# A change to a kernel

A Trainium2 kernel in Tile for eight cores. Each change is traced through the code before it is run; then its result is given, and at the end why.

## The inputs

From the reference program:

~~~python
D_MODEL = 1024
BATCH = 1
SEQ = 1024
DEPTH = 2
GRID_W = 64
HEAD_DIM = 64
BLOCK = 128
A_HEADS = 8
A_KV = 2
B_HEADS = 8
B_KV = 2
WINDOW = 128
C_HEADS = 16
NA_ROWS = 8
NA_COLS = 16
MEM_LEN = 256
M_HEADS = 4
M_HEAD_DIM = 128
MEM_W = M_HEADS * M_HEAD_DIM
REL_BUCKETS = 32
REL_MAX_DIST = 128
ROPE_THETA = 10000.0
EPS = 1e-6
MIX_EVEN = A_HEADS * HEAD_DIM + B_HEADS * HEAD_DIM + MEM_W
MIX_ODD = C_HEADS * HEAD_DIM + MEM_W
SPLIT_EVEN = [A_HEADS * HEAD_DIM, A_KV * HEAD_DIM, A_KV * HEAD_DIM,
              B_HEADS * HEAD_DIM, B_KV * HEAD_DIM, B_KV * HEAD_DIM,
              MEM_W, MIX_EVEN]
SPLIT_ODD = [C_HEADS * HEAD_DIM, C_HEADS * HEAD_DIM, C_HEADS * HEAD_DIM,
             MEM_W, MIX_ODD]
IN_EVEN = sum(SPLIT_EVEN)
IN_ODD = sum(SPLIT_ODD)
N_EVEN = (DEPTH + 1) // 2
N_ODD = DEPTH // 2
kernel_name = "hybrid_grid_encoder_block"
_drawn_inputs = setup_float32
def setup_float32(seed: int = 0) -> dict:
    key = jax.random.key(0)
    ks = jax.random.split(key, 16)
    f32 = jnp.float32
    nrm = lambda k, shp: jax.random.normal(k, shp, dtype=f32)
    return {
        "x": nrm(ks[0], (BATCH, SEQ, D_MODEL)),
        "mem": nrm(ks[1], (BATCH, MEM_LEN, D_MODEL)),
        "norm_gain": 1.0 + 0.05 * nrm(ks[2], (DEPTH, D_MODEL)),
        "mem_norm_gain": 1.0 + 0.05 * nrm(ks[3], (D_MODEL,)),
        "w_in_even": nrm(ks[4], (N_EVEN, D_MODEL, IN_EVEN)) * D_MODEL ** -0.5,
        "w_out_even": nrm(ks[5], (N_EVEN, MIX_EVEN, D_MODEL)) * MIX_EVEN ** -0.5,
        "q_norm_a": 1.0 + 0.05 * nrm(ks[6], (N_EVEN, HEAD_DIM)),
        "k_norm_a": 1.0 + 0.05 * nrm(ks[7], (N_EVEN, HEAD_DIM)),
        "sink_b": 0.5 * nrm(ks[8], (N_EVEN, B_HEADS)),
        "rel_bias": 0.5 * nrm(ks[9], (REL_BUCKETS, B_HEADS)),
        "w_in_odd": nrm(ks[10], (N_ODD, D_MODEL, IN_ODD)) * D_MODEL ** -0.5,
        "w_out_odd": nrm(ks[11], (N_ODD, MIX_ODD, D_MODEL)) * MIX_ODD ** -0.5,
        "rpb_c": 0.5 * nrm(ks[12], (N_ODD, C_HEADS, 2 * NA_ROWS - 1, 2 * NA_COLS - 1)),
        "w_mem_kv": nrm(ks[13], (DEPTH, D_MODEL, 2 * MEM_W)) * D_MODEL ** -0.5,
        "final_norm_gain": 1.0 + 0.05 * nrm(ks[14], (D_MODEL,)),
    }
def setup_float32(seed=0):
    import zlib
    import numpy as np
    out = dict(_drawn_inputs(seed))
    spreads = {}
    factors = {'norm_gain': 5.645,
     'mem_norm_gain': 8.0,
     'q_norm_a': 8.0,
     'k_norm_a': 8.0,
     'sink_b': 8.0,
     'rel_bias': 3.356}
    for name, (base, spread) in spreads.items():
        noise = np.random.default_rng([zlib.crc32(name.encode()), seed]).standard_normal(out[name].shape)
        drawn = base * np.exp(spread * noise) if base else spread * noise
        out[name] = __import__('jax').numpy.asarray(drawn.astype(out[name].dtype))
    for name, factor in factors.items():
        out[name] = (out[name] * factor).astype(out[name].dtype)
    return out
def setup_inputs():
    return {k: jnp.asarray(v).astype(jnp.bfloat16) for k, v in setup_float32(0).items()}
~~~

## The kernel

This version passes the check below. Parts that the changes do not touch are left out, as marked.

~~~python
from collections import deque
import numpy as np
from concourse import bass, mybir
BF = mybir.dt.bfloat16
F16 = mybir.dt.float16
F32 = mybir.dt.float32
AF = mybir.ActivationFunctionType
ALU = mybir.AluOpType
AX = mybir.AxisListType
EPS = 1e-6
NEG = -1.0e9
GROUPS = [list(range(8))]
# ... lines 13 to 42 left out
    for half in range(2):
# ... lines 44 to 53 left out
def kernel(tc, ins, outs):
# ... lines 55 to 62 left out
    d_id = nc.inline_tensor(np.eye(128, dtype=np.float16), name="ident")
# ... lines 64 to 69 left out
    with ExitStack() as st:
# ... lines 71 to 76 left out
        st.enter_context(tc.manual_schedule(engines={E.PE, E.Activation, E.DVE}))
# ... lines 78 to 82 left out
        def T(shape, dt, name):
            return cp.tile(shape, dt, name=name, tag=shared.get(name, name))
        def W(shape, dt, name, bufs=None, tag=None):
            kw = {} if bufs is None else {"bufs": bufs}
            return wk.tile(shape, dt, name=name, tag=tag or name, **kw)
        def accp():
            return pG.tile([128, 512], F32, name="acc", tag="G")
        def sps():
            return pS.tile([128, 1024], F32, name="S", tag="S")
        def tps():
            return pG.tile([128, 1024], F16, name="PT", tag="G")
        held = []
        def ld(**kw):
            d = nc.sync.dma_start(**kw)
            for b in held:
                after(d, b)
            return d
# ... lines 100 to 107 left out
        xt = T([128, 1024], BF, "xt")
        ld(out=xt[:], in_=ins["x"][0])
        gains = T([1, 4, 1024], BF, "gains")
        ld(out=gains[:, 0:2, :], in_=ins["norm_gain"][:, :].rearrange("(o a) d -> o a d", o=1))
        ident = T([128, 128], F16, "ident")
        ld(out=ident[:], in_=d_id[:])
        wkv = T([128, 8, 512], BF, "wkv")
        ld(out=wkv[:, :, 0:256], in_=we[:, :, 512:768])
        rope = T([128, 128], F32, "rope")
        ld(out=rope[:], in_=d_rope[bass.ds(pid * 128, 128), :])
        gqk = T([128, 2, 64], BF, "gqk")
        ld(out=gqk[:, 1, :], in_=ins["k_norm_a"][0].partition_broadcast(128))
        ld(out=wkv[:, :, 256:512], in_=we[:, :, 1280:1536])
        ld(out=gqk[:, 0, :], in_=ins["q_norm_a"][0].partition_broadcast(128))
        ld(out=gains[:, 2, :], in_=ins["mem_norm_gain"][:].rearrange("(o d) -> o d", o=1))
        ld(out=gains[:, 3, :], in_=ins["final_norm_gain"][:].rearrange("(o d) -> o d", o=1))
        wqa = T([128, 8, 512], BF, "wqa")
        ld(out=wqa[:], in_=we[:, :, 0:512])
        memt = T([128, 2, 1024], BF, "memt")
        ld(out=memt[:], in_=ins["mem"][0].rearrange("(j p) d -> p j d", p=128))
        relb = T([33, 8], BF, "relb")
        nc.vector.memset(relb[32:33, :], 1.0)
        ld(out=relb[0:32, :], in_=ins["rel_bias"][:, :])
        ohb = T([33, 512], BF, "ohb")
        ld(out=ohb[:], in_=d_oh[:])
        wm = T([128, 2, 8, 128], BF, "wm")
# ... lines 134 to 136 left out
        wqb = T([128, 8, 512], BF, "wqb")
        wqm = [T([128, 8, 512], BF, "wqm0")]
# ... lines 139 to 141 left out
        wg0 = T([128, 3, 8, 512], BF, "wg0")
        wout = [T([128, 12, 1024], BF, "wout0")]
        def load_wg(i):
            ld(out=wg0[:, i], in_=we[:, :, 2048 + 512 * i : 2560 + 512 * i])
        def load_wout(l, order=(0, 1, 2)):
            src = ins["w_out_even" if l == 0 else "w_out_odd"][0].rearrange("(k p) n -> p k n", p=128)
            for i in order:
                ld(out=wout[l][:, 4 * i : 4 * i + 4, :], in_=src[:, 4 * i : 4 * i + 4, :])
        ones = T([1, 128], BF, "ones")
        nc.vector.memset(ones[:], 32.0)
        mhalf = T([128, 8], F32, "mhalf")
        nc.gpsimd.memset(mhalf[:], -0.5)
        gb = [T([128, 1024], BF, f"gb{i}") for i in range(4)]
# ... lines 155 to 163 left out
        def rope_gain(dst, gi, sc):
# ... lines 165 to 167 left out
            for a in range(2):
                v = lambda ap: ap.rearrange("p (h a i) -> p h a i", h=2, a=2)
                last = nc.vector.scalar_tensor_tensor(
# ... lines 171 to 178 left out
        def rsqrt_sum(ss, n, width):
            r = W([128, width], F32, f"rt{width}")
            nc.gpsimd.tensor_scalar(r[:], ss, n * EPS, None, op0=ALU.add)
            nc.gpsimd.tensor_tensor(r[:], r[:], mhalf[:, 0:width], op=ALU.pow)
            return r
        def norm_rows(src, gain, dst):
            ss = W([128, 1], F32, "nss")
            junk = W([128, 1024], BF, "njunk", bufs=1)
            nc.scalar.activation(junk[:], src, AF.Square, accum_out=ss[:])
            r = rsqrt_sum(ss[:], 1024, 1)
            for n in range(2):
                c = slice(512 * n, 512 * n + 512)
# ... lines 191 to 210 stand in the diff
                for k in range(4 * n, 4 * n + 4):
                    nc.tensor.transpose(pt[:, 128 * k : 128 * k + 128], src[:, 128 * k : 128 * k + 128], ident[:])
                v = pt[:, 512 * n : 512 * n + 512].rearrange("p (k t) -> p k t", k=4)
                (nc.vector.tensor_copy if n == 0 else nc.scalar.copy)(dst[:, 4 * n : 4 * n + 4], v)
        def proj(hT, w):
# ... lines 216 to 223 left out
        warm = T([128, 512], BF, "warm")
        nc.gpsimd.memset(warm[:], 0.0)
        pw = accp()
        for i in range(4):
            nc.tensor.matmul(pw[:], lhsT=warm[:, 0:128], rhs=warm[:], start=True, stop=True)
        hT0 = T([128, 8, 128], F16, "hT0")
# ... lines 230 to 251 left out
        ps = accp()
# ... lines 253 to 273 left out
        pt = tps()
# ... lines 275 to 286 left out
        def headpair_view(t):
            return t[:].rearrange("p (t g d) -> p g t d", t=4, g=2)
        def transpose4(src, dst):
            pt = tps()
            for j in range(4):
                nc.tensor.transpose(pt[:, 128 * j : 128 * j + 128], src[:, 128 * j : 128 * j + 128], ident[:])
# ... lines 293 to 302 stand in the diff
        nc.vector.tensor_tensor(
# ... lines 304 to 323 stand in the diff
        biasB = T([128, 8, 385], BF, "biasB")
        held.append(hold)
        load_wg(0)
# ... lines 327 to 335 stand in the diff
        load_wg(1)
        load_wout(0, (0, 2, 1))
        nc.gpsimd.tensor_copy(biasB[:, :, 384], sinkb[:])
        nc.gpsimd.tensor_scalar(biasB[:, :, 0:128], biasB[:, :, 0:128], edg[:, 0:1], None, op0=ALU.add)
        nc.gpsimd.tensor_scalar(biasB[:, :, 256:384], biasB[:, :, 256:384], edg[:, 1:2], None, op0=ALU.add)
# ... lines 341 to 348 left out
        ld(out=tdr[:].rearrange("h r c -> (h r) c"), in_=tz[:])
        wgm1 = T([128, 8, 512], BF, "wgm1")
        wqm.append(T([128, 8, 512], BF, "wqm1"))
        ld(out=wqm[1][:], in_=wo_[:, :, 3072:3584])
        ld(out=tdr[:, 4:19, 16:47], in_=ins["rpb_c"][0, bass.ds(pid * 2, 2), :, :])
        ld(out=wgm1[:], in_=wo_[:, :, 4608:5120])
# ... lines 355 to 368 left out
        ld(out=cmask[:], in_=d_cm[:])
# ... lines 370 to 375 left out
        for h in range(2):
            bc = biasC[:, h].rearrange("p u a y b -> p (u a y b)")
            nc.gpsimd.tensor_tensor(bc, bc, cmask[:], op=ALU.add)
        load_qkvg(2)
# ... lines 380 to 439 stand in the diff
                nc.tensor.transpose(d.pt[:, 128 * j : 128 * j + 128], chunk(j), ident[:])
            d.PTs = W([128, 1024], F16, "PTs", bufs=3)
        def pv(dst, PTs, j0, n, vchunk):
            for j in range(n):
                nc.tensor.matmul(
                    dst, lhsT=PTs[:, 128 * (j0 + j) : 128 * (j0 + j) + 128], rhs=vchunk(j),
                    start=(j == 0), stop=(j == n - 1),
                )
        def recip(dn, n):
            rd = W([128, n], F32, f"rd{n}", bufs=4)
            nc.vector.reciprocal(rd[:], dn)
            return rd
        def gated(dst, acc, rd, gate):
# ... lines 453 to 459 stand in the diff
                d.nm = W([128, d.heads], F32, f"nm{d.heads}", bufs=4)
                v = d.S[:].rearrange("p (h k) -> p h k", h=d.heads)[:, :, 0 : d.keys]
                nc.vector.tensor_reduce(d.nm[:], v, axis=AX.X, op=ALU.max, negate=True)
            def ex(d):
                d.dn = W([128, d.heads], F32, f"dn{d.heads}", bufs=4)
# ... lines 465 to 473 left out
            def tr(d):
                transposes(d, d.chunk, sum(d.split) // 128)
            def ev_v(d):
                if d.split[0]:
                    nc.vector.tensor_copy(d.PTs[:, 0 : d.split[0]], d.pt[:, 0 : d.split[0]])
            def ev_s(d):
                a, b = d.split[0], sum(d.split)
                if b > a:
                    nc.scalar.copy(d.PTs[:, a:b], d.pt[:, a:b])
            def pv(d):
                d.acc = accp()
                n = sum(d.split) // 128 // d.heads
                for h in range(d.heads):
                    pv(d.acc[:, d.dv * h : d.dv * h + d.dv], d.PTs, n * h, n, lambda j: d.val(h, j))
            def fin(d):
                rd = recip(d.dn[:], d.heads)
                for h in range(d.heads):
                    y, gate = d.dest(h)
                    gated(y, d.acc[:, d.dv * h : d.dv * h + d.dv], rd[:, h : h + 1], gate)
        y0 = T([128, 1536], F16, "y0")
        gs0 = T([128, 1536], F16, "gs0")
        qbT = T([128, 4, 128], F16, "qbT")
        class ItemA(Item):
            fin_needs = ("gate0",)
            def __init__(d, h):
                d.h, d.g, d.t = h, h // 4, h % 4
            def score(d):
                d.S = sps()
                p = slice(64 * d.g, 64 * d.g + 64)
                for j in range(2):
                    nc.tensor.matmul(
                        d.S[:, 512 * j : 512 * j + 512], lhsT=qaT[p, d.t, :], rhs=every[p, 1 + 4 * j : 5 + 4 * j, 0:128],
                        start=True, stop=True,
                    )
            def val(d, h, j):
                return every[:, 1 + j, 128 + 64 * d.g : 192 + 64 * d.g]
            def dest(d, h):
                c = slice(64 * d.h, 64 * d.h + 64)
                return y0[:, c], gs0[:, c]
# ... lines 513 to 518 stand in the diff
                d.S = sps()
                for g in range(2):
                    p = slice(64 * g, 64 * g + 64)
# ... lines 522 to 532 left out
                return vwin[:, j, 64 * g : 64 * g + 64]
            def dest(d, g):
                o = 512 + 64 * (4 * g + d.t)
# ... lines 536 to 541 stand in the diff
                d.S = sps()
                for h in range(4):
                    nc.tensor.matmul(
                        d.S[:, 256 * h : 256 * h + 256], lhsT=d.qmT[:, h, :],
                        rhs=mall[:, h, 256 * d.l : 256 * d.l + 256], start=True, stop=True,
                    )
            def val(d, h, j):
                return mvs[d.l][:, j, 128 * h : 128 * h + 128]
# ... lines 550 to 673 stand in the diff
        with tc.collective(replica_groups=GROUPS, shared_outs=[hall[:]], sems=1) as cc:
            (recv,) = cc.sems
            cc.remote_dma_broadcast_einops(
                hall[:].rearrange("p r k t -> p r (k t)"), hT1[:].rearrange("p k t -> p (k t)"),
# ... lines 678 to 680 left out
        gsm = T([128, 512], F16, "gsm")
        ym = T([128, 512], F16, "ym")
# ... lines 683 to 693 stand in the diff
        c0s = (0, 8, 24, 32)
        vs = T([128, 4, 4, 128], F16, "vs")
# ... lines 696 to 754 stand in the diff
        class ItemC(Item):
            heads, keys = 2, 384
# ... lines 757 to 764 stand in the diff
                    p = slice(64 * h, 64 * h + 64)
                    nc.tensor.matmul(
                        d.S[:, 512 * h : 512 * h + 384],
                        lhsT=qTc[p, d.half, d.s, :],
# ... lines 769 to 773 left out
            def mx(d):
# ... lines 775 to 783 left out
            def ex(d):
                d.dn = W([128, 2], F32, "dn2", bufs=4)
                d.P = W([128, 1024], F16, "P", bufs=3)
                for h in range(2):
                    nc.scalar.activation(
# ... lines 789 to 797 stand in the diff
                rd = recip(d.dn[:], 2)
                nc.vector.tensor_tensor(
                    yts[d.half][:, d.s].rearrange("p (g d) -> p g d", g=2),
                    d.acc[:, 0:128].rearrange("p (g d) -> p g d", g=2),
# ... lines 802 to 823 stand in the diff
        fill("v0", projT_steps(2, 0, post_v))
        fill("v1", projT_steps(2, 1, post_v))
        fill("vs", vs_steps())
# ... lines 827 to 843 stand in the diff
            cc.remote_dma_broadcast_einops(
                yTr[:], yTc[:].rearrange("p (s t) -> p s t", s=8), remote_sem=recv, rearrange="R p S f -> S p R f"
# ... lines 846 to 862 stand in the diff
            cc.remote_dma_broadcast_einops(oall[:], ob[:], remote_sem=recv, repeat="R p f -> S p R f")
            cc.wait_inc(recv, 16, acquire=[oall[:]])
        nc.sync.dma_start(out=out[0].rearrange("(r p) d -> p r d", p=128), in_=oall[:])
~~~

## The check

Each version is built for the chip and then run in the instruction-level simulator with its race detector on. The run must end, and the outputs must be finite and agree with the reference within bounds. A version can fail by a data race, a semaphore race, a deadlock, NaN or inf, wrong values, a read of memory that it has not written, or a refusal by the build. The simulator fills memory that was never written with NaN and refuses most reads of bytes that still belong to an earlier tile. Tile gives a tile its slot at its first write; tiles of one tag take their slots in the order in which the code first writes them, while other ready work may be reordered; a deadlock over slots is found when the kernel is built. The race detector takes semaphore waits and drains, with what follows from them, as order. Queue order serves between TensorE's matmuls and transposes, except in the row-tile case below; on another engine it does not order a compute instruction's write after an earlier compute instruction's read, whatever the distance. It also counts as data races, when nothing orders them, two engines on one PSUM bank and 32-partition quadrant, reads included; two matmuls from different row tiles of one tiling mode into one bank and quadrant; and two Pool instructions in which different Q7 cores both read or both write the same 16 partitions, the cores being counted from each operand's start partition. A wait on an engine's compute instruction covers its earlier compute instructions. Most reads of SBUF or PSUM bytes last written under another tensor's name are refused, padding included.

## Change 1, to the kernel above

~~~diff
--- before.py
+++ after.py
@@ -191,20 +191,24 @@
                 nc.vector.scalar_tensor_tensor(
                     out=dst[:, c], in0=src[:, c], scalar=r[:], in1=gain[:, c], op0=ALU.mult, op1=ALU.mult
                 )
-        def norm_halves(src, gain, dst):
+        def norm_halves(src, gain, dst, nm):
             ss = W([128, 2], F32, "nss2")
             junk = W([128, 1024], BF, "njunk", bufs=1)
             for n in range(2):
                 c = slice(512 * n, 512 * n + 512)
                 nc.scalar.activation(junk[:, c], src[:, c], AF.Square, accum_out=ss[:, n : n + 1])
+            half = W([128, 512], F32, "nhalf", bufs=1, tag="th")
+            nc.gpsimd.tensor_tensor(half[:], src[:, 0:512], gain[:, 0:512], op=ALU.mult)
             st_ = W([128, 1], F32, "nst")
-            nc.vector.tensor_tensor(st_[:], ss[:, 0:1], ss[:, 1:2], op=ALU.add)
-            r = rsqrt_sum(st_[:], 1024, 1)
-            for n in range(2):
-                c = slice(512 * n, 512 * n + 512)
-                nc.vector.scalar_tensor_tensor(
-                    out=dst[:, c], in0=src[:, c], scalar=r[:], in1=gain[:, c], op0=ALU.mult, op1=ALU.mult
-                )
+            nc.vector.scalar_tensor_tensor(
+                out=st_[:], in0=ss[:, 0:1], scalar=1024 * EPS, in1=ss[:, 1:2], op0=ALU.add, op1=ALU.add
+            )
+            r = W([128, 1], F32, "rt1")
+            nc.gpsimd.tensor_tensor(r[:], st_[:], mhalf[:, 0:1], op=ALU.pow)
+            nc.scalar.activation(dst[:, 0:512], half[:], AF.Copy, scale=r[:])
+            nc.vector.scalar_tensor_tensor(
+                out=dst[:, 512:1024], in0=src[:, 512:1024], scalar=r[:], in1=gain[:, 512:1024], op0=ALU.mult, op1=ALU.mult
+            )
         def transpose8(src, dst):
             pt = tps()
             for n in range(2):
@@ -293,10 +297,13 @@
             nc.vector.tensor_copy(dst, pt[:, 0:512].rearrange("p (t q) -> p t q", t=4))
         hold = rope_gain(cgq, 0, 1.0)
         ps = proj(hT0, wqa)
+        qa_ps = ps
         qa = T([128, 512], F16, "qa")
         sq8 = W([128, 8, 64], F32, "sq8", bufs=1, tag="th")
         nc.scalar.activation(sq8[:].rearrange("p h d -> p (h d)"), ps[:], AF.Square)
         ss8 = W([128, 8], F32, "ss8", bufs=1)
+        mgs = T([128, 2, 1024], F32, "mgs")
+        nc.vector.tensor_tensor(mgs[:, 0, :], memt[:, 0, :], gb[2][:], op=ALU.mult)
         nc.vector.reduce_sum(ss8[:], sq8[:], axis=AX.X)
         r = rsqrt_sum(ss8[:], 64, 8)
         t = rope_of(ps[:], 8, cgq, nc.vector.tensor_tensor)
@@ -304,20 +311,19 @@
             headpair_view(qa), t[:].rearrange("p (g t) d -> p g t d", g=2),
             r[:].rearrange("p (g t) -> p g t", g=2).unsqueeze(3).to_broadcast([128, 2, 4, 64]), op=ALU.mult,
         )
-        memn = T([128, 2, 1024], F16, "memn")
-        mgs = T([128, 2, 1024], F32, "mgs")
-        for j in range(2):
-            ss = W([128, 1], F32, "nss")
-            junk = W([128, 1024], BF, "njunk", bufs=1)
-            nc.scalar.activation(junk[:], memt[:, j, :], AF.Square, accum_out=ss[:])
-            r = rsqrt_sum(ss[:], 1024, 1)
-            mg = mgs[:, j, :]
-            nc.gpsimd.tensor_tensor(mg, memt[:, j, :], gb[2][:], op=ALU.mult)
-            nc.scalar.activation(memn[:, j, :], mg, AF.Copy, scale=r[:])
         ps = accp()
         nc.tensor.matmul(ps[0:8, :], lhsT=relb[:], rhs=ohb[:], start=True, stop=True)
         fb = T([8, 512], BF, "fb")
         nc.scalar.copy(fb[:], ps[0:8, :])
+        memn = T([128, 2, 1024], F16, "memn")
+        mss = W([128, 2], F32, "mss", bufs=1)
+        for j in range(2):
+            junk = W([128, 1024], BF, "njunk", bufs=1)
+            nc.scalar.activation(junk[:], memt[:, j, :], AF.Square, accum_out=mss[:, j : j + 1])
+        mg1 = nc.gpsimd.tensor_tensor(mgs[:, 1, :], memt[:, 1, :], gb[2][:], op=ALU.mult)
+        mr = rsqrt_sum(mss[:], 1024, 2)
+        for j in range(2):
+            nc.scalar.activation(memn[:, j, :], mgs[:, j, :], AF.Copy, scale=mr[:, j : j + 1])
         qaT = T([128, 4, 128], F16, "qaT")
         transpose4(qa, qaT[:])
         fbd = dr.tile([8, 512], BF, name="fbd")
@@ -327,9 +333,9 @@
         load_wm(1)
         ld(out=fbd[:], in_=fb[:])
         ld(out=wqm[0][:], in_=we[:, :, 1536:2048])
+        ld(out=biasB[:, :, 0:384], in_=bass.AP(fbd[:].tensor, 0, [[1, 128], [512, 8], [1, 384]]))
         load_wg(2)
         ld(out=wqb[:], in_=we[:, :, 768:1280])
-        ld(out=biasB[:, :, 0:384], in_=bass.AP(fbd[:].tensor, 0, [[1, 128], [512, 8], [1, 384]]))
         ld(out=edg[:], in_=d_edge[bass.ds(pid * 128, 128), :])
         ld(out=sinkb[:], in_=ins["sink_b"][0].partition_broadcast(128))
         ld(out=flip[:], in_=d_flip[:])
@@ -380,60 +386,162 @@
         load_qkvg(3)
         wout.append(T([128, 12, 1024], BF, "wout1"))
         held.clear()
-        fills, done = deque(), set()
-        def pump(us):
-            while fills and us > 0:
-                name, gen = fills[0]
-                try:
-                    c = next(gen)
-                except StopIteration:
-                    done.add(name)
-                    fills.popleft()
+        clk = {"pe": 28.5, "dve": 28.5, "act": 28.5}
+        posts = {"pe": deque(), "dve": deque(), "act": deque()}
+        fills, done = [], {}
+        def run(e, cost, ready, fn):
+            while posts[e] and posts[e][0][1] <= max(clk[e], ready - 0.05):
+                run_post(e)
+            clk[e] = max(clk[e], ready) + cost
+            fn()
+            return clk[e]
+        def run_post(e):
+            cost, ready, fn, f = posts[e].popleft()
+            clk[e] = max(clk[e], ready) + cost
+            fn()
+            advance(f, clk[e])
+        def advance(f, t):
+            try:
+                f["req"] = f["gen"].send(t)
+            except StopIteration:
+                done[f["name"]] = t
+                fills.remove(f)
+                return
+            if f["req"][0] == "wait":
+                settle(f)
+            elif f["req"][0] != "pe":
+                e, cost, ready, fn = f["req"]
+                posts[e].append((cost, ready, fn, f))
+                f["req"] = None
+        def settle(f):
+            names = f["req"][1]
+            if all(n in done for n in names):
+                advance(f, max(done[n] for n in names))
+                return True
+            return False
+        def fill(name, gen):
+            f = {"name": name, "gen": gen, "req": None, "on": False}
+            fills.append(f)
+            advance(f, None)
+        def fill_step():
+            active = 0
+            for f in fills:
+                if f["req"] is None or f["on"]:
+                    active += 1
+            for f in list(fills):
+                if f["req"] is None or f not in fills:
                     continue
-                if c is None:
+                if f["req"][0] == "wait" and not (settle(f) and f in fills and f["req"] and f["req"][0] == "pe"):
+                    continue
+                if not f["on"] and active >= 2:
                     break
-                us -= c
+                e, cost, ready, fn = f["req"]
+                if ready <= clk["pe"] + 0.1:
+                    f["on"] = True
+                    clk["pe"] = max(clk["pe"], ready) + cost
+                    fn()
+                    advance(f, clk["pe"])
+                    return True
+            return False
+        def pe(cost, ready, fn):
+            while clk["pe"] + 0.15 < ready and fill_step():
+                pass
+            return run("pe", cost, ready, fn)
         def ensure(*names):
             for name in names:
                 while name not in done:
-                    pump(0.01)
-        def fill(name, gen):
-            fills.append((name, gen))
-        def proj_steps(hT, w, post):
-            ps = accp()
-            for k in range(8):
-                nc.tensor.matmul(ps[:], lhsT=hT[:, k, :], rhs=w[:, k, :], start=(k == 0), stop=(k == 7))
-                yield 0.25
-            yield None
-            post(ps)
-            yield 0.0
-        def transpose4_steps(src, dst, eng):
-            pt = tps()
-            for j in range(4):
-                nc.tensor.transpose(pt[:, 128 * j : 128 * j + 128], src[:, 128 * j : 128 * j + 128], ident[:])
-                yield 0.066
-            yield None
-            evac_on(eng, dst, pt[:, 0:512].rearrange("p (t q) -> p t q", t=4))
-            yield 0.0
+                    f = next(f for f in fills if f["name"] == name)
+                    if f["req"] is not None and f["req"][0] == "wait":
+                        ensure(*f["req"][1])
+                        settle(f)
+                    elif f["req"] is None:
+                        for e in posts:
+                            while any(p[3] is f for p in posts[e]):
+                                run_post(e)
+                    else:
+                        e, cost, ready, fn = f["req"]
+                        while clk["pe"] + 0.15 < ready and fill_step():
+                            pass
+                        if f["req"] is not None and f in fills and f["req"][3] is fn:
+                            f["on"] = True
+                            clk["pe"] = max(clk["pe"], ready) + cost
+                            fn()
+                            advance(f, clk["pe"])
+            return max([done[n] for n in names], default=0.0)
+        def flush():
+            for _ in range(100000):
+                if not fills and not any(posts.values()):
+                    return
+                if not fill_step():
+                    if any(posts.values()):
+                        run_post(next(e for e in posts if posts[e]))
+                    else:
+                        clk["pe"] += 0.1
+        def warm_pe(n):
+            pw = accp()
+            for _ in range(n):
+                nc.tensor.matmul(pw[:], lhsT=warm[:, 0:128], rhs=warm[:], start=True, stop=True)
+            clk["pe"] += 0.25 * n
+        def mm_steps(n, ready, mm, cost=0.25):
+            st = {}
+            def one(k):
+                if k == 0:
+                    st["ps"] = accp()
+                mm(st["ps"], k)
+            t = ready
+            for k in range(n):
+                t = yield ("pe", cost, ready, lambda: one(k))
+            return st["ps"], t + 0.2
+        def proj_steps(hT, w, ready):
+            return mm_steps(
+                8, ready,
+                lambda ps, k: nc.tensor.matmul(ps[:], lhsT=hT[:, k, :], rhs=w[:, k, :], start=(k == 0), stop=(k == 7)),
+            )
         def evac_on(eng, dst, src):
-            if eng == "v":
+            if eng == "dve":
                 nc.vector.tensor_copy(dst, src)
             else:
                 nc.scalar.copy(dst, src)
-        def gate_steps(hT, w, dst):
-            ps = accp()
-            for k in range(8):
-                nc.tensor.matmul(ps[:], lhsT=hT[:, k, :], rhs=w[:, k, :], start=(k == 0), stop=(k == 7))
-                yield 0.25
-            yield None
+        def transpose_steps(srcs, ready, evacs):
+            st = {}
+            def one(j):
+                if j == 0:
+                    st["pt"] = tps()
+                nc.tensor.transpose(st["pt"][:, 128 * j : 128 * j + 128], srcs[j], ident[:])
+            t = ready
+            for j in range(len(srcs)):
+                t = yield ("pe", 0.066, ready, lambda: one(j))
+            t += 0.2
+            end = t
+            for e, cost, fn in evacs:
+                end = max(end, (yield (e, cost, t, lambda: fn(st["pt"]))))
+            return end + 0.1
+        def transpose4_steps(src, dst, eng, ready):
+            return transpose_steps(
+                [src[:, 128 * j : 128 * j + 128] for j in range(4)], ready,
+                [(eng, 0.33 if eng == "dve" else 0.48,
+                  lambda pt: evac_on(eng, dst, pt[:, 0:512].rearrange("p (t q) -> p t q", t=4)))],
+            )
+        def gate_post(ps, t, dst):
             th = W([128, 512], F32, "th", bufs=1)
-            nc.scalar.activation(th[:], ps[:], AF.Tanh, scale=0.5)
-            yield None
-            nc.vector.scalar_tensor_tensor(out=dst, in0=th[:], scalar=1.0, in1=ps[:], op0=ALU.add, op1=ALU.mult)
-            yield 0.0
-        def query_steps(hT, w, q, view, scale, qT):
-            yield from proj_steps(hT, w, lambda ps: nc.scalar.mul(view(q), *((ps[:].rearrange("p (g t d) -> p g t d", g=2, t=4) if view is headpair_view else ps[:]), scale)))
-            yield from transpose4_steps(q, qT, "v")
+            t = yield ("act", 0.48, t, lambda: nc.scalar.activation(th[:], ps[:], AF.Tanh, scale=0.5))
+            yield (
+                "dve", 0.6, t + 0.13,
+                lambda: nc.vector.scalar_tensor_tensor(
+                    out=dst, in0=th[:], scalar=1.0, in1=ps[:], op0=ALU.add, op1=ALU.mult
+                ),
+            )
+        def gate_steps(hT, w, dst, ready):
+            ps, t = yield from proj_steps(hT, w, ready)
+            yield from gate_post(ps, t, dst)
+        def query_steps(hT, w, q, pairs, scale, qT, ready):
+            ps, t = yield from proj_steps(hT, w, ready)
+            if pairs:
+                fn = lambda: nc.scalar.mul(headpair_view(q), ps[:].rearrange("p (g t d) -> p g t d", g=2, t=4), scale)
+            else:
+                fn = lambda: nc.scalar.mul(q[:], ps[:], scale)
+            t = yield ("act", 0.48, t, fn)
+            yield from transpose4_steps(q, qT, "dve", t + 0.1)
         def transposes(d, chunk, n):
             d.pt = tps()
             for j in range(n):
@@ -453,7 +561,8 @@
             nc.vector.scalar_tensor_tensor(out=dst, in0=acc, scalar=rd, in1=gate, op0=ALU.mult, op1=ALU.mult)
         class Item:
             heads, keys, dv, split = 1, 1024, 64, (384, 640)
-            needs, fin_needs = (), ()
+            needs, fin_needs, pv_needs = (), (), ()
+            c_score, c_mx, c_ex, c_tr, c_evv, c_evs, c_pv, c_fin = 0.55, 1.13, 1.09, 0.55, 0.27, 0.58, 0.28, 0.4
             def score(d):
                 d.S = sps()
             def mx(d):
@@ -513,6 +622,7 @@
         class ItemB(Item):
             heads, keys, split = 2, 385, (384, 384)
             needs, fin_needs = ("qb",), ("gate1",)
+            c_score, c_mx, c_ex, c_tr, c_evv, c_evs, c_pv, c_fin = 0.82, 0.87, 1.12, 0.4, 0.27, 0.37, 0.2, 0.6
             def __init__(d, t):
                 d.t = t
             def score(d):
@@ -536,6 +646,7 @@
                 return y0[:, o : o + 64], gs0[:, o : o + 64]
         class ItemM(Item):
             heads, keys, dv, split = 4, 256, 128, (512, 512)
+            c_score, c_mx, c_ex, c_tr, c_evv, c_evs, c_pv, c_fin = 0.53, 1.13, 1.8, 0.53, 0.33, 0.48, 0.53, 1.3
             def __init__(d, l, qmT, y, gate, yoff, needs=(), fin_needs=()):
                 d.l, d.qmT, d.y, d.gate, d.yoff, d.needs, d.fin_needs = l, qmT, y, gate, yoff, needs, fin_needs
             def score(d):
@@ -550,124 +661,133 @@
             def dest(d, h):
                 o = d.yoff + 128 * h
                 return d.y[:, o : o + 128], d.gate[:, o : o + 128]
-        def pipeline(items, quota, hooks={}):
+        def pipeline(items, hooks={}, slots=2, early_release=False):
             n = len(items)
+            free = [0.0, 0.0]
             for k in range(-3, n + 1):
                 at = lambda j: items[j] if 0 <= j < n else None
-                if at(k):
-                    at(k).tr()
-                if at(k + 1):
-                    at(k + 1).ex()
-                if at(k + 2):
-                    at(k + 2).mx()
-                if at(k):
-                    at(k).ev_v()
-                if at(k - 1):
-                    at(k - 1).pv()
-                if at(k):
-                    at(k).ev_s()
-                if at(k - 1):
-                    ensure(*at(k - 1).fin_needs)
-                    at(k - 1).fin()
+                a = at(k + 1)
+                if a:
+                    a.t_ex = run("act", a.c_ex, a.t_mx + 0.13, a.ex)
+                a = at(k + 2)
+                if a:
+                    a.t_mx = run("dve", a.c_mx, a.t_score + 0.2, a.mx)
+                a = at(k)
+                if a:
+                    t = pe(a.c_tr, a.t_ex + 0.1, a.tr) + 0.2
+                    a.t_pt = max(
+                        run("dve", a.c_evv, t, a.ev_v) if a.c_evv else t, run("act", a.c_evs, t, a.ev_s) if a.c_evs else t
+                    )
+                a = at(k - 1)
+                if a:
+                    t = ensure(*a.pv_needs)
+                    t = pe(a.c_pv, max(t, a.t_pt + 0.1), a.pv) + 0.2
+                    t = max(t, ensure(*a.fin_needs) + 0.1)
+                    a.t_fin = run("dve", a.c_fin, t, a.fin)
                 for f in hooks.get(k, ()):
                     f()
-                pump(quota)
-                if at(k + 3):
-                    ensure(*at(k + 3).needs)
-                    at(k + 3).score()
+                a = at(k + 3)
+                if a:
+                    t = ensure(*a.needs)
+                    b = at(k + 1)
+                    if b:
+                        t = max(t, (b.t_mx if early_release else b.t_ex) + 0.1)
+                    a.t_score = pe(a.c_score, t, a.score)
         memT = T([128, 8, 256], F16, "memT")
         mpay = T([128, 512], F16, "mpay")
         mall = T([128, 8, 512], F16, "mall")
         mvs = [T([128, 2, 512], F16, "mv0"), T([128, 2, 512], F16, "mv1")]
+        mem_end = []
         def mem_steps():
+            t = 30.0
             for j in range(2):
-                pt = tps()
-                for k in range(8):
-                    nc.tensor.transpose(pt[:, 128 * k : 128 * k + 128], memn[:, j, 128 * k : 128 * k + 128], ident[:])
-                    yield 0.066
-                yield None
-                for n, e in ((0, "v"), (1, "s")):
-                    evac_on(
+                t = yield from transpose_steps(
+                    [memn[:, j, 128 * k : 128 * k + 128] for k in range(8)], 28.5 + j,
+                    [(e, c, lambda pt, n=n, e=e: evac_on(
                         e, memT[:, 4 * n : 4 * n + 4, 128 * j : 128 * j + 128],
                         pt[:, 512 * n : 512 * n + 512].rearrange("p (k t) -> p k t", k=4),
-                    )
+                    )) for n, e, c in ((0, "dve", 0.33), (1, "act", 0.48))],
+                )
             for l in range(2):
-                ps = accp()
-                for k in range(8):
-                    nc.tensor.matmul(ps[:, 0:256], lhsT=wm[:, l, k, :], rhs=memT[:, k, :], start=(k == 0), stop=(k == 7))
-                    yield 0.13
-                yield None
-                nc.scalar.copy(mpay[:, 256 * l : 256 * l + 256], ps[:, 0:256])
+                ps, t = yield from mm_steps(
+                    8, max(t, 30.5),
+                    lambda ps, k: nc.tensor.matmul(
+                        ps[:, 0:256], lhsT=wm[:, l, k, :], rhs=memT[:, k, :], start=(k == 0), stop=(k == 7)
+                    ), 0.13,
+                )
+                t = yield ("act", 0.27, t, lambda: nc.scalar.copy(mpay[:, 256 * l : 256 * l + 256], ps[:, 0:256]))
             with tc.collective(replica_groups=GROUPS, shared_outs=[mall[:]], sems=1) as cc:
                 (recv,) = cc.sems
                 cc.remote_dma_broadcast_einops(mall[:], mpay[:], remote_sem=recv, repeat="R p f -> S p R f")
                 cc.wait_inc(recv, 16, acquire=[mall[:]])
-            yield 0.0
+            mem_end.append(t + 10.0)
         def mv_steps(l):
-            pt = tps()
-            for j in range(2):
-                for h in range(4):
-                    nc.tensor.transpose(
-                        pt[:, 512 * j + 128 * h : 512 * j + 128 * h + 128],
-                        mall[:, 4 + h, 256 * l + 128 * j : 256 * l + 128 * j + 128],
-                        ident[:],
-                    )
-                    yield 0.066
-            yield None
-            for j, e in ((0, "v"), (1, "s")):
-                if e == "v":
-                    nc.vector.tensor_scalar(mvs[l][:, j], pt[:, 512 * j : 512 * j + 512], 0.5, None, op0=ALU.mult)
-                else:
-                    nc.scalar.mul(mvs[l][:, j], pt[:, 512 * j : 512 * j + 512], 0.5)
-            yield 0.0
+            yield ("wait", ("mall",))
+            fns = {
+                "dve": lambda pt: nc.vector.tensor_scalar(mvs[l][:, 0], pt[:, 0:512], 0.5, None, op0=ALU.mult),
+                "act": lambda pt: nc.scalar.mul(mvs[l][:, 1], pt[:, 512:1024], 0.5),
+            }
+            yield from transpose_steps(
+                [mall[:, 4 + h, 256 * l + 128 * j : 256 * l + 128 * j + 128] for j in range(2) for h in range(4)],
+                mem_end[0], [("dve", 0.33, fns["dve"]), ("act", 0.48, fns["act"])],
+            )
         def gain_steps(i):
             for n in range(2):
-                ps = accp()
-                nc.tensor.matmul(ps[:], lhsT=ones[:], rhs=gains[:, i, 512 * n : 512 * n + 512], start=True, stop=True)
-                yield 0.25
-                yield None
-                nc.scalar.copy(gb[i][:, 512 * n : 512 * n + 512], ps[:])
-            yield 0.0
+                ps, t = yield from mm_steps(
+                    1, 28.0,
+                    lambda ps, k: nc.tensor.matmul(
+                        ps[:], lhsT=ones[:], rhs=gains[:, i, 512 * n : 512 * n + 512], start=True, stop=True
+                    ),
+                )
+                yield ("act", 0.48, t, lambda: nc.scalar.copy(gb[i][:, 512 * n : 512 * n + 512], ps[:]))
         yT0 = T([128, 12, 128], F16, "yT0")
         x1 = T([128, 1024], F32, "x1")
         x1_done = []
-        def out_steps(src, ks):
+        def add_x1(ps, src, c):
+            x1_done.insert(0, nc.vector.tensor_tensor(x1[:, c], ps[:], src[:, c], op=ALU.add))
+        def out_steps(src, ks, ready):
             for n in range(2):
                 c = slice(512 * n, 512 * n + 512)
-                ps = accp()
-                for i, k in enumerate(ks):
-                    nc.tensor.matmul(
-                        ps[:], lhsT=yT0[:, k, :], rhs=wout[0][:, k, c], start=(i == 0), stop=(i == len(ks) - 1)
-                    )
-                    yield 0.25
-                yield None
-                x1_done.insert(0, nc.vector.tensor_tensor(x1[:, c], ps[:], src[:, c], op=ALU.add))
-            yield 0.0
+                ps, t = yield from mm_steps(
+                    len(ks), ready,
+                    lambda ps, i: nc.tensor.matmul(
+                        ps[:], lhsT=yT0[:, ks[i], :], rhs=wout[0][:, ks[i], c], start=(i == 0), stop=(i == len(ks) - 1)
+                    ),
+                )
+                t = yield ("dve", 0.6, t, lambda: add_x1(ps, src, c))
         qb = T([128, 512], F16, "qb")
         qm0 = W([128, 512], F16, "qm")
         qmT0 = W([128, 4, 128], F16, "qmT")
-        plain = lambda t: t[:]
+        fill("gate0", gate_steps(hT0, wg0[:, 0], gs0[:, 0:512], 28.7))
         fill("gain3", gain_steps(3))
-        fill("gate0", gate_steps(hT0, wg0[:, 0], gs0[:, 0:512]))
-        fill("mem", mem_steps())
-        fill("qm", query_steps(hT0, wqm[0], qm0, plain, 128.0**-0.5, qmT0[:]))
-        fill("gate2", gate_steps(hT0, wg0[:, 2], gs0[:, 1024:1536]))
-        fill("qb", query_steps(hT0, wqb, qb, headpair_view, 0.125, qbT[:]))
+        fill("mall", mem_steps())
+        fill("qm", query_steps(hT0, wqm[0], qm0, False, 128.0**-0.5, qmT0[:], 33.4))
+        fill("gate2", gate_steps(hT0, wg0[:, 2], gs0[:, 1024:1536], 39.0))
+        fill("qb", query_steps(hT0, wqb, qb, True, 0.125, qbT[:], 42.2))
         fill("mv0", mv_steps(0))
-        fill("gate1", gate_steps(hT0, wg0[:, 1], gs0[:, 512:1024]))
-        fill("mv1", mv_steps(1))
+        fill("gate1", gate_steps(hT0, wg0[:, 1], gs0[:, 512:1024], 45.5))
+        item_m0 = ItemM(0, qmT0, y0, gs0, 1024, ("mall", "qm", "mv0"), ("gate2",))
+        items = [ItemA(h) for h in range(8)] + [item_m0] + [ItemB(t) for t in range(4)]
         def queue_am():
-            fill("yTa", transpose4_steps(y0[:, 0:512], yT0[:, 0:4, :], "s"))
-            fill("yTm0", transpose4_steps(y0[:, 1024:1536], yT0[:, 8:12, :], "s"))
-            fill("out_am", out_steps(xt, (0, 1, 2, 3, 8, 9, 10, 11)))
-        item_m0 = ItemM(0, qmT0, y0, gs0, 1024, ("mem", "qm", "mv0"), ("gate2",))
-        items = [ItemA(h) for h in range(8)] + [item_m0] + [ItemB(t) for t in range(4)]
-        pipeline(items, 0.75, {10: (queue_am,)})
-        fill("yTb", transpose4_steps(y0[:, 512:1024], yT0[:, 4:8, :], "v"))
-        fill("out_b", out_steps(x1, (4, 5, 6, 7)))
+            fill("yTa", transpose4_steps(y0[:, 0:512], yT0[:, 0:4, :], "act", items[7].t_fin + 0.1))
+            fill("yTm0", transpose4_steps(y0[:, 1024:1536], yT0[:, 8:12, :], "act", item_m0.t_fin + 0.1))
+            def chain():
+                yield ("wait", ("yTa", "yTm0"))
+                yield from out_steps(xt, (0, 1, 2, 3, 8, 9, 10, 11), max(done["yTa"], done["yTm0"], 54.7))
+            fill("out_am", chain())
+            fill("mv1", mv_steps(1))
+        pipeline(items, {9: (queue_am,)})
+        ensure("out_am")
+        t = items[-1].t_fin + 0.1
+        def last():
+            t_ = yield from transpose4_steps(y0[:, 512:1024], yT0[:, 4:8, :], "dve", t)
+            yield from out_steps(x1, (4, 5, 6, 7), t_)
+        fill("out_b", last())
         ensure("out_b")
+        flush()
+        warm_pe(10)
         h1 = T([128, 1024], F16, "h1")
-        norm_halves(x1[:], gb[1][:], h1[:])
+        norm_halves(x1[:], gb[1][:], h1[:], "g1")
         hT1 = T([128, 8, 128], F16, "hT1")
         transpose8(h1, hT1[:])
         hall = T([128, 8, 8, 128], F16, "hall")
@@ -683,11 +803,12 @@
         yTm = T([128, 4, 128], F16, "yTm")
         qm1 = W([128, 512], F16, "qm")
         qmT1 = W([128, 4, 128], F16, "qmT")
-        fill("qm1", query_steps(hT1, wqm[1], qm1, plain, 128.0**-0.5, qmT1[:]))
-        fill("gm1", gate_steps(hT1, wgm1, gsm[:]))
-        pipeline([ItemM(1, qmT1, ym, gsm, 0, ("qm1",), ("gm1",))], 2.2)
-        fill("yTm", transpose4_steps(ym, yTm[:], "v"))
-        ensure("yTm")
+        t0 = max(clk.values())
+        for e in clk:
+            clk[e] = t0
+        t_hall = t0 + 8.2
+        fill("qm1", query_steps(hT1, wqm[1], qm1, False, 128.0**-0.5, qmT1[:], t0))
+        fill("gm1", gate_steps(hT1, wgm1, gsm[:], t0))
         qTc = T([128, 2, 4, 128], F16, "qTc")
         kTc = T([128, 1024], F16, "kTc")
         gTc = T([128, 1024], F16, "gTc")
@@ -696,59 +817,50 @@
         vT = T([128, 4, 512], F16, "vT")
         hold_k = []
         def projT_steps(j, half, post):
-            ps = accp()
-            for k in range(8):
-                nc.tensor.matmul(
+            ps, t = yield from mm_steps(
+                8, t_hall,
+                lambda ps, k: nc.tensor.matmul(
                     ps[:], lhsT=wqkvg[:, k, j, :], rhs=hall[:, 4 * half : 4 * half + 4, k, :],
                     start=(k == 0), stop=(k == 7),
-                )
-                yield 0.25
-            yield None
-            yield from post(ps, half)
-        def post_k(ps, half):
-            hold_k.append(
-                (nc.scalar.copy if half else nc.vector.tensor_copy)(kTc[:, 512 * half : 512 * half + 512], ps[:])
-            )
-            yield 0.0
-        def post_q(ps, half):
-            nc.scalar.mul(
-                qTc[:, half].rearrange("p s (r c) -> p r s c", c=16),
-                ps[:].rearrange("p (r s c) -> p r s c", r=8, s=4)[:, ::-1, :, ::-1],
-                0.125,
-            )
-            yield 0.0
-        def post_v(ps, half):
+                ),
+            )
+            yield from post(ps, half, t)
+        def post_k(ps, half, t):
+            def fn():
+                hold_k.append(
+                    (nc.scalar.copy if half else nc.vector.tensor_copy)(kTc[:, 512 * half : 512 * half + 512], ps[:])
+                )
+            yield ("act" if half else "dve", 0.5 if half else 0.6, t, fn)
+        def post_q(ps, half, t):
+            yield (
+                "act", 0.48, t,
+                lambda: nc.scalar.mul(
+                    qTc[:, half].rearrange("p s (r c) -> p r s c", c=16),
+                    ps[:].rearrange("p (r s c) -> p r s c", r=8, s=4)[:, ::-1, :, ::-1],
+                    0.125,
+                ),
+            )
+        def post_v(ps, half, t):
             pvw = ps[:].rearrange("p (r c) -> p r c", c=64)
             for s in range(4):
                 dst = vT[:, s, 256 * half : 256 * half + 256].rearrange("p (r c) -> p r c", c=32)
+                src = pvw[:, :, c0s[s] : c0s[s] + 32]
                 if s % 2:
-                    nc.scalar.mul(dst, pvw[:, :, c0s[s] : c0s[s] + 32], 0.5)
+                    yield ("act", 0.27, t, lambda: nc.scalar.mul(dst, src, 0.5))
                 else:
-                    nc.vector.tensor_scalar(dst, pvw[:, :, c0s[s] : c0s[s] + 32], 0.5, None, op0=ALU.mult)
-                if s == 1:
-                    yield None
-            yield 0.0
-        def post_g(ps, half):
-            th = W([128, 512], F32, "th", bufs=1)
-            nc.scalar.activation(th[:], ps[:], AF.Tanh, scale=0.5)
-            yield None
-            nc.vector.scalar_tensor_tensor(
-                out=gTc[:, 512 * half : 512 * half + 512], in0=th[:], scalar=1.0, in1=ps[:], op0=ALU.add, op1=ALU.mult
-            )
-            yield 0.0
+                    yield ("dve", 0.33, t, lambda: nc.vector.tensor_scalar(dst, src, 0.5, None, op0=ALU.mult))
+        def post_g(ps, half, t):
+            yield from gate_post(ps, t, gTc[:, 512 * half : 512 * half + 512])
         def vs_steps():
+            yield ("wait", ("v0", "v1"))
             for s2 in range(2):
-                pt = tps()
-                for j in range(8):
-                    s, rc = 2 * s2 + j // 4, j % 4
-                    nc.tensor.transpose(pt[:, 128 * j : 128 * j + 128], vT[:, s, 128 * rc : 128 * rc + 128], ident[:])
-                    yield 0.066
-                yield None
-                for n, e in ((0, "v"), (1, "s")):
-                    evac_on(
+                yield from transpose_steps(
+                    [vT[:, 2 * s2 + j // 4, 128 * (j % 4) : 128 * (j % 4) + 128] for j in range(8)],
+                    max(done["v0"], done["v1"]) + 0.1,
+                    [(e, c, lambda pt, n=n, e=e: evac_on(
                         e, vs[:, 2 * s2 + n].rearrange("p r c -> p (r c)"), pt[:, 512 * n : 512 * n + 512]
-                    )
-            yield 0.0
+                    )) for n, e, c in ((0, "dve", 0.33), (1, "act", 0.48))],
+                )
         sbr = T([128, 3, 2, 384], F32, "sbr")
         yts = [W([128, 4, 128], F16, "yt"), W([128, 4, 128], F16, "yt")]
         yTc = T([128, 1024], F16, "yTc")
@@ -757,8 +869,10 @@
             def __init__(d, half, s):
                 d.half, d.s = half, s
                 d.split = (0, 768) if s % 2 else (768, 0)
-                d.needs = (("k1", "q1") if half else ("k1", "q0"))
-                d.fin_needs = ("vs",)
+                d.needs = ("k0", "k1", "q1") if half else ("k0", "k1", "q0")
+                d.c_score, d.c_mx, d.c_ex, d.c_tr, d.c_pv, d.c_fin = 0.3, 0.97, 1.2, 0.5, 0.2, 0.3
+                d.c_evv, d.c_evs = (0.0, 0.69) if s % 2 else (0.47, 0.0)
+                d.pv_needs = ("vs",)
             def score(d):
                 d.S = sps()
                 for h in range(2):
@@ -789,9 +903,6 @@
                         d.P[:, 384 * h : 384 * h + 384], d.sb[:, h], AF.Exp, bias=d.nm[:, h : h + 1], scale=-1.0,
                         accum_out=d.dn[:, h : h + 1],
                     )
-            def pv(d):
-                ensure("vs")
-                Item.pv(d)
             def val(d, h, j):
                 return vs[:, d.s, d.half + j, 64 * h : 64 * h + 64]
             def fin(d):
@@ -802,22 +913,20 @@
                     rd[:].unsqueeze(2).to_broadcast([128, 2, 64]),
                     op=ALU.mult,
                 )
-        def finish_c(half):
-            pt = tps()
-            for s in range(4):
-                nc.tensor.transpose(pt[:, 128 * s : 128 * s + 128], yts[half][:, s, :], ident[:])
-                yield 0.066
-            yield None
+        def finish_c(half, ready):
             vw = lambda ap: ap[:, 512 * half : 512 * half + 512].rearrange("p (r s c) -> p s r c", r=8, s=4)
-            for s2 in range(2):
+            def part(s2):
                 c = slice(2 * s2, 2 * s2 + 2)
-                nc.vector.tensor_tensor(
+                return lambda pt: nc.vector.tensor_tensor(
                     vw(yTc[:])[:, c],
                     pt[:, 0:512].rearrange("p (s r c) -> p s r c", s=4, r=8)[:, c, ::-1, ::-1],
                     vw(gTc[:])[:, c],
                     op=ALU.mult,
                 )
-            yield 0.0
+            ensure(f"g{half}")
+            yield from transpose_steps(
+                [yts[half][:, s, :] for s in range(4)], ready, [("dve", 0.2, part(0)), ("dve", 0.2, part(1))]
+            )
         fill("k0", projT_steps(1, 0, post_k))
         fill("k1", projT_steps(1, 1, post_k))
         fill("q0", projT_steps(0, 0, post_q))
@@ -827,17 +936,21 @@
         fill("q1", projT_steps(0, 1, post_q))
         fill("g0", projT_steps(3, 0, post_g))
         fill("g1", projT_steps(3, 1, post_g))
+        item_m1 = ItemM(1, qmT1, ym, gsm, 0, ("qm1",), ("gm1",))
+        pipeline([item_m1])
+        fill("yTm", transpose4_steps(ym, yTm[:], "act", item_m1.t_fin + 0.1))
         ensure("k0")
         held.append(hold_k[0])
         load_wout(1, (2, 0, 1))
         held.clear()
+        citems = [ItemC(half, s) for half in range(2) for s in range(4)]
         pipeline(
-            [ItemC(half, s) for half in range(2) for s in range(4)], 1.0,
-            {5: (lambda: fill("fc0", finish_c(0)),)},
+            citems, {5: (lambda: fill("fc0", finish_c(0, citems[3].t_fin + 0.1)),)}, early_release=True
         )
-        ensure("fc0")
-        fill("fc1", finish_c(1))
+        ensure("fc0", "yTm")
+        fill("fc1", finish_c(1, citems[7].t_fin + 0.1))
         ensure("fc1")
+        flush()
         yTr = T([128, 8, 128], F16, "yTr")
         with tc.collective(replica_groups=GROUPS, shared_outs=[yTr[:]], sems=1) as cc:
             (recv,) = cc.sems
@@ -846,17 +959,19 @@
             )
             cc.wait_inc(recv, 16, acquire=[yTr[:]])
         x2 = T([128, 1024], F32, "x2")
-        for n in range(2):
-            ps = accp()
-            for i in range(12):
-                k = (8, 9, 10, 11, 0, 1, 2, 3, 4, 5, 6, 7)[i]
-                lh = yTm[:, k - 8, :] if k >= 8 else yTr[:, k, :]
-                nc.tensor.matmul(
-                    ps[:], lhsT=lh, rhs=wout[1][:, k, 512 * n : 512 * n + 512], start=(i == 0), stop=(i == 11)
-                )
-            nc.vector.tensor_tensor(x2[:, 512 * n : 512 * n + 512], ps[:], x1[:, 512 * n : 512 * n + 512], op=ALU.add)
+        px = [accp(), accp()]
+        for ks in ((8, 9, 10, 11), (0, 1, 2, 3, 4, 5, 6, 7)):
+            for n in range(2):
+                c = slice(512 * n, 512 * n + 512)
+                for k in ks:
+                    lh = yTm[:, k - 8, :] if k >= 8 else yTr[:, k, :]
+                    nc.tensor.matmul(px[n][:], lhsT=lh, rhs=wout[1][:, k, c], start=(k == 8), stop=(k == 7))
+                if ks[0] == 0:
+                    nc.vector.tensor_tensor(x2[:, c], px[n][:], x1[:, c], op=ALU.add)
+            if ks[0] == 8:
+                warm_pe(6)
         ob = T([128, 1024], BF, "ob")
-        norm_halves(x2[:], gb[3][:], ob[:])
+        norm_halves(x2[:], gb[3][:], ob[:], "g3")
         oall = T([128, 8, 1024], BF, "oall")
         with tc.collective(replica_groups=GROUPS, shared_outs=[oall[:]], sems=1) as cc:
             (recv,) = cc.sems
~~~

### Trace

**Step 1. Hunks in order.**
- `norm_halves`: new parameter `nm`; the first half goes Pool (`half`, tag "th", bufs=1) then Activation; the eps add moves into a DVE op; `rt1` is built directly.
- Query/memory block: `mgs[:, 0, :]` moves to DVE, earlier; the memory norm moves behind `fb`; new `mss`, and a width-2 `rsqrt_sum`.
- Loads: the `biasB` DMA moves ahead of `load_wg(2)` and `wqb`.
- Fill machinery: a build-time clock (`clk`, `posts`, `fills`, `done`) decides the emission order on PE, DVE and Activation.
- Items: cost fields and `pv_needs`.
- `pipeline`: new order ex(k+1), mx(k+2), tr/ev(k), pv/fin(k-1), score(k+3).
- Fills become request generators; `warm_pe(10)` is added.
- Layer 1: `yTm` is deferred, `citems` added.
- Output: `px` holds two banks with `warm_pe(6)` between two k groups.

**Step 2. `norm_halves` values.** `st_` = ss0 + 1024·EPS + ss1, the sum that `rsqrt_sum(st_, 1024, 1)` formed. `r` is `st_` to the power -0.5 through `mhalf[:, 0:1]`. `ones` holds 32.0, so gb carries gain·√1024. First half: `half = src*gain`, then Copy scaled by `r`; second half unchanged. Pool operands are all SBUF (`x1`, `x2`, gb), which respects the Trainium skill's PSUM rule that GpSimd cannot touch it. Every operand starts at partition 0, so the Q7 cores stay on their own 16 partitions. `half` is 512 × 4 = 2048 bytes, the same as `th` and `sq8`. `nm` is unused. Values agree.

**Step 3. Does the moved `mgs` read something unwritten?** `nc.vector.tensor_tensor(mgs[:, 0, :], memt[:, 0, :], gb[2][:], ...)` needs gb[2]. The lines between the new and the old place are all printed and none writes gb[2], so its writer precedes both. Both inputs start in quadrant 0. `mgs[:, 1, :]` comes from Pool before the Activation copies, and `mss` columns 0 and 1 are both written before `rsqrt_sum(mss[:], 1024, 2)`, which uses `mhalf[:, 0:2]` of 8 columns. Whether a shared tag covers `mgs` stands in left-out lines; the DVE work it jumps over reads `sq8`, `ss8`, `ps`, `cgq` and `t`.

**Step 4. `biasB` DMA.** It reads `fbd`, whose write `ld(out=fbd[:], in_=fb[:])` is still emitted earlier. `fb` needs `relb`, `ohb` and one matmul, nothing from `load_wg(2)` or `wqb`. No loop through the SP queue appears.

**Step 5. Late-bound lambdas.** `lambda: one(k)`, `lambda: fn(st["pt"])` and the `dst, src` lambdas of `post_v` capture loop variables. Does one run after its variable moved on? `run_post` calls `fn()` before `advance`, and the generator is suspended until `send`. `fill_step` and `ensure` have the same order. For k = 0, 3 and 7 each call sees its own k.

**Step 6. Can `settle` meet a request that is no longer "wait"?** In `ensure`, `ensure(*f["req"][1])` is followed by `settle(f)`. If a `fill_step` inside had already settled f, `f["req"][1]` would be a float and the build would throw. For `vs` the names are v0 and v1; each ends in an Activation post (s=3), so the last one enters `done` inside `run_post`, and the loop then exits without another `fill_step`. yTa and yTm0 also end in posts. For `mv0`, "mall" comes first in `needs`; `mall` itself ends after an Activation post. `f["req"][3]` is safe, since waits are yielded only first.

**Step 7. Names.** Needed, among others: gate0, gate1, gate2, mall, qm, mv0, qb, vs, k0, k1, q0, q1, qm1, gm1, g0, g1. Each is filled before its first `ensure`. `queue_am` runs at k=9 after fin(8), so `items[7].t_fin` and `item_m0.t_fin` exist. fc0's hook at k=5 follows fin(4), so the four half-0 items are done. mv1 is emptied by `flush()`, ahead of `ItemM(1, ...)`.

**Step 8. S slots.** k=-3: score 0. k=-2: mx 0, score 1. k=-1: ex 0, mx 1, score 2; S0 is released by ex 0, leaving S1 and S2. Middle, k=4: ex 5, mx 6, score 7; S6 and S7 live. Last, k=n: only pv/fin. Two live S tiles at most, as in the old order. P: ex(k+1) now precedes tr(k), so two live of 3. PTs: k and k-1, two of 3. dn: k-1, k, k+1, three of 4.

**Step 9. G slots.** `if not f["on"] and active >= 2: break` lets two fills hold one bank each. pt is evacuated in the lines after tr, before acc opens. Worst case: two fills, one forced by `ensure(*a.fin_needs)`, and acc: four. At the end, `px[0]`, `px[1]` and pw make three. The bufs count of pG is not printed; two S tiles take four of the eight banks, which leaves room for four.

**Step 10. Tag "th" with bufs=1, two gates in flight.** g0 and g1 can overlap. Suppose Activation emits th(g0) and th(g1) before DVE emits g0's product. th(g1) then waits on that product. A cycle needs a DVE instruction in front of it that depends on Activation work behind th(g1). The post's ready time is th(g0)'s end + 0.13; any such DVE instruction is modelled at least 0.48 later, and `run` first drains posts with `ready <= max(clk[e], ready - 0.05)`. An earlier head of the DVE queue has a ready time of at most PE time + 0.2, and the score or pv behind the dependent instruction advances PE further. In `ensure`, [g0, g1] on Activation is followed at once by both DVE posts; in `flush`, DVE is emptied before Activation. No cycle.

**Step 11. PSUM conflicts.** Evacuations split one pt bank between DVE and Activation, and Tile serialises same-bank pairs within a tensor. The warm matmuls write a bank of their own. The Trainium skill's PSUM page says `first_mm` clears the bits of its whole bank, so pw's `start=True` leaves the open px groups alone. The px group order 8..11, 0..7 has `start=(k == 8)` and `stop=(k == 7)`: one start, one stop, 12 products.

**Step 12. Late reads of `warm`, and deferred `yTm`.** `warm` is written by the Pool memset and now read much later. Whether a later tile shares its tag stands in left-out lines; nothing printed gives it another owner. `ym` stays unread until the yTm transposes, which `ensure("fc0", "yTm")` places before `yTm` is used. `hold_k[0]` exists after `ensure("k0")`.

**Step 13. Weighing.** No certain fault was found. The riskiest new access is the second gate's write of `th`, closed by the post drain in `run`. What remains is unseen tag sharing for `warm`, `ym` and `mgs`, and pG's depth; these would show as a deadlock at build. The forecast is that the version passes.

Verdict before the run: it passes the check (chance of passing: 79 in 100).

### Result

The version passed the check.

## Why change 1 passed

A near version read memory that it had not written, or went out of bounds:

~~~text
concourse.bass_interp.WorkerFailure: Worker process crashed during simulation: 1 (exit code 1), 2 (exit code 1), 3 (exit code 1), 4 (exit code 1), 5 (exit code 1), 6 (exit code 1), 7 (exit code 1), 8 (exit code 1)
Worker 1 raised RuntimeError: Attempt to read data for sbuf tensor memT_369 (id: 73) accessed memory that's uninitialized
(The other workers' errors are in this exception's `raised`, and on stderr.)
~~~

From that version to this one:

~~~diff
--- before.py
+++ after.py
@@ -704,5 +704,5 @@
                 t = yield from transpose_steps(
                     [memn[:, j, 128 * k : 128 * k + 128] for k in range(8)], 28.5 + j,
-                    [(e, c, lambda pt: evac_on(
+                    [(e, c, lambda pt, n=n, e=e: evac_on(
                         e, memT[:, 4 * n : 4 * n + 4, 128 * j : 128 * j + 128],
                         pt[:, 512 * n : 512 * n + 512].rearrange("p (k t) -> p k t", k=4),
@@ -858,5 +858,5 @@
                     [vT[:, 2 * s2 + j // 4, 128 * (j % 4) : 128 * (j % 4) + 128] for j in range(8)],
                     max(done["v0"], done["v1"]) + 0.1,
-                    [(e, c, lambda pt: evac_on(
+                    [(e, c, lambda pt, n=n, e=e: evac_on(
                         e, vs[:, 2 * s2 + n].rearrange("p r c -> p (r c)"), pt[:, 512 * n : 512 * n + 512]
                     )) for n, e, c in ((0, "dve", 0.33), (1, "act", 0.48))],
~~~

The place where the change could most easily have broken is the evacuation lists in `mem_steps` and `vs_steps`. Each list is a comprehension over `n, e, c`. It is finished before `transpose_steps` starts, and its lambdas run only later, through `fn(st["pt"])`. The rule is Python's: a lambda looks up a free variable when it is called, and a finished comprehension leaves it at its last value.

`lambda pt, n=n, e=e:` binds both values when each lambda is made. One call therefore copies `pt[:, 0:512]` on DVE into slabs 0 to 3 of `memT`. The other copies `pt[:, 512:1024]` on Activation into slabs 4 to 7, for j = 0 and j = 1.

In the near version the lambdas had only `pt`, so both calls used n = 1 and "act". Slabs 4 to 7 were written twice and slabs 0 to 3 never. The matmuls read `memT[:, k, :]` from k = 0. The message names `memT_369` as uninitialized; the reader is likely that first matmul. `vs[:, 0]` and `vs[:, 2]` would have stayed unwritten in the same way (not run).

The other builders are safe: `part(s2)` is a factory, the `fns` lambdas name fixed columns, and `one(k)` runs while its generator is suspended.

On a chip. No chip run of this version is shown, and a pass in the simulator leaves that open.

The trace in hindsight. Step 3 has one slip on which nothing turns: it lists `ss8` among the reads of the DVE work, but DVE writes it in `nc.vector.reduce_sum(ss8[:], sq8[:], axis=AX.X)` and Pool reads it in `rsqrt_sum`. Step 5 decided it, but only in part. Its argument, "the generator is suspended until `send`", holds for `one(k)`, `fn` and the `post_v` lambdas. It does not cover a comprehension already finished, where `n=n, e=e` does the work, and no step names that line. Step 13 put the main risk on `th` instead.

Steps 3, 9 and 12 rest on left-out lines: the earlier writer of `gb[2]`, the slot counts of pG and pS, and the tags of `warm` and `mgs`. Step 10 rests on modelled times. The pass settles these doubts for the build and the simulator: no slot deadlock and no read of another tile's bytes was found.

To carry over. When straight-line code becomes deferred callbacks, check for each lambda whether its loop variable has moved on, or its loop or comprehension has already ended, when it is called. For each such case check that the varying names are bound at creation, and count which slices of the destination get written.
